# A change to a kernel

A Trainium2 kernel in Tile for eight cores. Each change is traced through the code before it is run; then its result is given, and at the end why.

## The inputs

From the reference program:

~~~python
D_MODEL = 1024
BATCH = 1
SEQ = 256
DEPTH = 2
D_FF = 2816
A_GROUPS = 4
A_GROUP_DIM = 128
A_WIDTH = A_GROUPS * A_GROUP_DIM
SGU_CHUNK = 128
B_HEADS = 8
HEAD_DIM = 64
B_WIDTH = B_HEADS * HEAD_DIM
MIX_WIDTH = A_WIDTH + B_WIDTH
IN_WIDTH = 2 * A_WIDTH + 3 * B_WIDTH
DILATED_BRANCHES = ((128, 1), (512, 4), (2048, 16))
HALF_STEPS = 64
ATT_BLOCK = 64
ROPE_THETA = 10000.0
POOL_WINDOWS = (2, 4, 8, 16)
POOL_GROUP_DIM = D_MODEL // len(POOL_WINDOWS)
N_EVEN = (DEPTH + 1) // 2
N_ODD = DEPTH // 2
RMS_EPS = 1e-6
NEG_BIG = -1e30
kernel_name = 'hybrid_sgu_dilated_pool_encoder'
_drawn_inputs = setup_float32
def setup_float32(seed: int = 0) -> dict:
    key = jax.random.key(0)
    ks = jax.random.split(key, 20)
    def nrm(k, shape, sc):
        return jax.random.normal(k, shape, jnp.float32) * sc
    def gain(k, shape):
        return 1.0 + 0.02 * jax.random.normal(k, shape, jnp.float32)
    return {
        'x': nrm(ks[0], (BATCH, SEQ, D_MODEL), 1.0),
        'ffn1_norm': gain(ks[1], (DEPTH, D_MODEL)),
        'ffn1_w_gate': nrm(ks[2], (DEPTH, D_MODEL, D_FF), D_MODEL ** -0.5),
        'ffn1_w_up': nrm(ks[3], (DEPTH, D_MODEL, D_FF), D_MODEL ** -0.5),
        'ffn1_w_down': nrm(ks[4], (DEPTH, D_FF, D_MODEL), D_FF ** -0.5),
        'mix_norm': gain(ks[5], (DEPTH, D_MODEL)),
        'even_w_in': nrm(ks[6], (N_EVEN, D_MODEL, IN_WIDTH), D_MODEL ** -0.5),
        'sgu_norm': gain(ks[7], (N_EVEN, A_GROUPS, A_GROUP_DIM)),
        'sgu_w_spatial': nrm(ks[8], (N_EVEN, A_GROUPS, SGU_CHUNK, SGU_CHUNK), SGU_CHUNK ** -0.5),
        'sgu_b_spatial': 1.0 + 0.1 * jax.random.normal(ks[9], (N_EVEN, A_GROUPS, SGU_CHUNK), jnp.float32),
        'attn_q_norm': gain(ks[10], (N_EVEN, HEAD_DIM)),
        'attn_k_norm': gain(ks[11], (N_EVEN, HEAD_DIM)),
        'even_w_out': nrm(ks[12], (N_EVEN, MIX_WIDTH, D_MODEL), MIX_WIDTH ** -0.5),
        'pool_w_group': nrm(ks[13], (N_ODD, len(POOL_WINDOWS), POOL_GROUP_DIM, POOL_GROUP_DIM), POOL_GROUP_DIM ** -0.5),
        'pool_scale': gain(ks[14], (N_ODD, D_MODEL)),
        'ffn2_norm': gain(ks[15], (DEPTH, D_MODEL)),
        'ffn2_w_gate': nrm(ks[16], (DEPTH, D_MODEL, D_FF), D_MODEL ** -0.5),
        'ffn2_w_up': nrm(ks[17], (DEPTH, D_MODEL, D_FF), D_MODEL ** -0.5),
        'ffn2_w_down': nrm(ks[18], (DEPTH, D_FF, D_MODEL), D_FF ** -0.5),
    }
def setup_float32(seed=0):
    import zlib
    import numpy as np
    out = dict(_drawn_inputs(seed))
    spreads = {}
    factors = {'ffn1_norm': 4.648,
     'mix_norm': 2.925,
     'sgu_norm': 7.097,
     'attn_q_norm': 8.0,
     'attn_k_norm': 8.0,
     'pool_scale': 5.034,
     'ffn2_norm': 6.144}
    for name, (base, spread) in spreads.items():
        noise = np.random.default_rng([zlib.crc32(name.encode()), seed]).standard_normal(out[name].shape)
        drawn = base * np.exp(spread * noise) if base else spread * noise
        out[name] = __import__('jax').numpy.asarray(drawn.astype(out[name].dtype))
    for name, factor in factors.items():
        out[name] = (out[name] * factor).astype(out[name].dtype)
    return out
def setup_inputs():
    return {k: jnp.asarray(v).astype(jnp.bfloat16) for k, v in setup_float32(0).items()}
~~~

## The kernel

This version passes the check below. Parts that the changes do not touch are left out, as marked.

~~~python
import math
import numpy as np
import ml_dtypes
import concourse.bass as bass
from concourse import mybir
BF = mybir.dt.bfloat16
F32 = mybir.dt.float32
ALU = mybir.AluOpType
ACTF = mybir.ActivationFunctionType
G = [list(range(8))]
SPLIT_R = {("f0", 1), ("m0", 0)}
ALL = ("core_a", "core_b", "hbm")
D = 1024
S = 256
FF = 352
EPS = 1e-6
WINDOWS = (2, 4, 8, 16)
TA = 120
TQ = 68
TB = 2 * TQ
MS = ((0, 128), (128, 128), (256, 96))
def input_shard_spec():
# ... lines 23 to 34 left out
def _attn_bias():
    i = np.arange(S)[:, None]
    j = np.arange(S)[None, :]
    c = np.zeros((S, S))
    for dil in (1, 4, 16):
        c += ((i - j) % dil == 0) & (np.abs(i - j) <= 64 * dil)
    b = np.where(c > 0, 8.0 * np.log(np.maximum(c, 1)), -1e30).astype(np.float32)
    return b.reshape(2, 128, S).transpose(1, 0, 2).copy()
def _rope():
    pos = np.arange(S, dtype=np.float32)
    inv = (10000.0 ** (-np.arange(0, 64, 2, dtype=np.float32) / 64)).astype(np.float32)
    ang = (pos[:, None] * inv[None, :]).astype(np.float32)
    ang = np.concatenate([ang, ang], -1)
    cos, sin = np.cos(ang), np.sin(ang)
    sin[:, :32] *= -1
    t = np.stack([cos, sin], 1).astype(np.float32)
    return t.reshape(2, 128, 2, 64).transpose(1, 0, 2, 3).copy()
def _pool_tables():
    T = np.zeros((4, S, S), np.float32)
    for g, win in enumerate(WINDOWS):
        lo = win // 2
        hi = win - 1 - lo
        for t in range(S):
            a, b = max(t - lo, 0), min(t + hi + 1, S)
            T[g, a:b, t] += 1.0 / (b - a)
            T[g, t, t] -= 1.0
    return T.astype(ml_dtypes.bfloat16)
def kernel(tc, ins, outs):
    nc = tc.nc
    out = outs[0]
    vec, act, pool, pe, sp = nc.vector, nc.scalar, nc.gpsimd, nc.tensor, nc.sync
    bias_t = nc.inline_tensor(_attn_bias(), name="attn_bias")
    rope_t = nc.inline_tensor(_rope(), name="rope_tab")
    pool_t = nc.inline_tensor(_pool_tables(), name="pool_tab")
    ident_t = nc.inline_tensor(np.eye(128, dtype=ml_dtypes.bfloat16), name="ident_bf")
    ET = mybir.EngineType
    with (
        tc.sbuf_pool(name="w", bufs=1) as wp,
        tc.sbuf_pool(name="x", bufs=1) as xp,
        tc.sbuf_pool(name="t", bufs=3) as tp,
        tc.psum_pool(name="pg", bufs=2) as pgu,
        tc.psum_pool(name="pd", bufs=1) as pdn,
        tc.psum_pool(name="pm", bufs=3) as pms,
        tc.psum_pool(name="pf", bufs=1) as pfl,
        tc.manual_schedule(engines={ET.PE, ET.DVE, ET.Activation, ET.Pool, ET.SP}),
    ):
        def W(shape, name, dt=BF):
            return wp.tile(shape, dt, name=name)
        def after(ins, *deps):
            for d in deps:
                tc.add_manual_dep(ins.ins, d.ins.name, mybir.DependencyInfo(mybir.DependencyClass.Sync, mybir.DependencyReason.DATA), reason="pace")
# ... lines 86 to 103 left out
        sp.dma_start(out=xtok[:, 0, :], in_=ins["x"][0, 0:128, :])
        act.dma_start(out=ident[:], in_=ident_t[:, :])
        act.dma_start(out=gr0[:], in_=ins["ffn1_norm"][0, :].rearrange("(k p) -> k p", p=128))
        def table(func):
            act.activation(dummy[:], neghalf[:], func)
# ... lines 109 to 165 left out
        chunk_i = iter(chunks)
        def release(n, dep):
            for j in range(n):
                c = next(chunk_i, None)
                if c is None:
                    return
                d = sp.dma_start(out=c[0], in_=c[1])
                if j == 0:
                    after(d, dep)
        agx, ssg, rcv = {}, {}, {}
        for st in ("f0", "m0", "f1", "f2", "m1", "f3"):
            for h in range(2):
                last = (st, h) == ("f3", 1)
                if st != "f0":
                    agx[st, h] = xp.tile([128, 8, TB if last else 128], BF, name=f"agx_{st}{h}")
                    ssg[st, h] = xp.tile([TQ, 8, 2] if last else [128, 8, 1], F32, name=f"ssg_{st}{h}")
                if st != "m1" and not last:
                    rcv[st, h] = xp.tile([128, 2, 8, 64] if (st, h) in SPLIT_R else [128, 8, 128], BF, name=f"rcv_{st}{h}")
        rcvl = [xp.tile([128, 8, TQ], BF, name=f"rcvl{q}") for q in range(2)]
        fin = [xp.tile([128, 8, 128], BF, name="fin0")] + [xp.tile([TQ, 8, 128], BF, name=f"fin1{q}") for q in range(2)]
        shared = [t[:] for t in (*agx.values(), *ssg.values(), *rcv.values(), *rcvl, *fin)]
        def xa(st, h, k):
            return agx[st, h][:, k, :]
        xl = xp.tile([128, TB], F32, name="xl")
        xres = [xp.tile([128, 128], F32, name="xres0")[:], xl[:, 128 - TA:]]
# ... lines 191 to 195 left out
        psw = pfl.tile([128, 512], F32, name="psf")
        for i in range(6):
            pe.matmul(psw[:], warm[:, 0:128], warm[:], start=True, stop=True)
        def rstd(ss_ap, n, name, cols=1):
            m = tp.tile([128, cols], F32, name=f"ms_{name}")
            if n == 1:
                vec.tensor_scalar(out=m[:], in0=ss_ap, scalar1=EPS, scalar2=None, op0=ALU.add)
            else:
                vec.tensor_scalar(out=m[:], in0=ss_ap, scalar1=1.0 / n, scalar2=EPS, op0=ALU.mult, op1=ALU.add)
            r = tp.tile([128, cols], F32, name=f"r_{name}")
            pool.tensor_tensor(out=r[:], in0=m[:], in1=neghalf[:].to_broadcast([128, cols]), op=ALU.pow)
            return m, r
        rts, mss = {}, {}
        def rt_step(st, h):
            m = tp.tile([128, 1], F32, name="ms_rtok")
            j = tp.tile([128, 8], F32, name="ssj")
            vec.tensor_tensor_reduce(out=j[:], in0=ssg[st, h][:, :, 0], in1=ones8[:], scale=1.0 / D, scalar=EPS, op0=ALU.mult, op1=ALU.add, accum_out=m[:])
            r = tp.tile([128, 1], F32, name="r_rtok")
            pool.tensor_tensor(out=r[:], in0=m[:], in1=neghalf[:], op=ALU.pow)
            mss[st, h], rts[st, h] = m, r
        psg = pms.tile([128, 8], BF, name="psm")
        pe.transpose(psg[:], gr0[:], ident[0:8, 0:8])
        vec.tensor_copy(out=gT0[:], in_=psg[:])
        vec.tensor_copy(out=identf[:], in_=ident[:])
        vec.tensor_scalar(out=ident2[:], in0=ident[:], scalar1=2.0, scalar2=None, op0=ALU.mult)
        x0 = [xp.tile([128, 8, 128], BF, name=f"x0{h}") for h in range(2)]
        def x_tr(h, psT):
            for k in range(8):
                pe.transpose(psT[k // 4][:, k % 4, :], xtok[:, h, k * 128:(k + 1) * 128], ident[:])
        def x_evac(h, psT):
# ... lines 226 to 230 left out
            junk = tp.tile([128, D], BF, name="junk")
            ss0 = tp.tile([128, 1], F32, name="ss0")
# ... lines 233 to 237 left out
        pA = [pms.tile([128, 4, 128], BF, name="psm") for _ in range(2)]
# ... lines 239 to 242 left out
        def rope_tables():
            for h in range(2):
                def r(c, a, b):
                    return rope[:, h, c, a:b].unsqueeze(1).to_broadcast([128, 2, b - a])
                pool.tensor_tensor(out=gc[:, h], in0=qkn[:], in1=r(0, 0, 64), op=ALU.mult)
                pool.tensor_tensor(out=gs[:, h, :, 0:32], in0=qkn[:, :, 32:64], in1=r(1, 0, 32), op=ALU.mult)
                pool.tensor_tensor(out=gs[:, h, :, 32:64], in0=qkn[:, :, 0:32], in1=r(1, 32, 64), op=ALU.mult)
        with tc.collective(replica_groups=G, shared_outs=shared, sems=56) as cc:
            sem_i = iter(cc.sems)
            def allgather(dst, src, pat):
                s = next(sem_i)
                inc = cc.remote_dma_broadcast_einops(dst, src, remote_sem=s, repeat=pat)
                cc.wait_inc(s, inc, acquire=[dst])
            def alltoall(dst, src):
                s = next(sem_i)
                inc = cc.remote_dma_broadcast_einops(dst, src, remote_sem=s, rearrange="R p S f -> S p R f")
                cc.wait_inc(s, inc, acquire=[dst])
            last_evac = [None]
            def evac(ps2, st, h, rel=0):
                snd = tp.tile([128, 8, 128], BF, name="snd")
                vec.tensor_copy(out=snd[:, 0:4, :], in_=ps2[0][:])
                i = act.copy(out=snd[:, 4:8, :], in_=ps2[1][:])
                alltoall(rcv[st, h][:], snd[:])
                last_evac[0] = i
                release(rel, i)
            def evac_split(ps2, st, h):
                for q in range(2):
                    t = slice(q * 64, q * 64 + 64)
                    snd = tp.tile([128, 8, 64], BF, name="snds")
                    vec.tensor_copy(out=snd[:, 0:4, :], in_=ps2[0][:, :, t])
                    last_evac[0] = act.copy(out=snd[:, 4:8, :], in_=ps2[1][:, :, t])
                    alltoall(rcv[st, h][:, q], snd[:])
            class Tail:
                def __init__(self, st, nst, h, half, rel):
                    self.a = (st, nst, h, half, rel)
                def red1(self):
                    st, nst, h, half, rel = self.a
                    self.ps = pms.tile([128, 128], F32, name="psm")
                    pe.matmul(self.ps[:], (ident2 if half else identf)[:], xres[h], start=True, stop=False)
                def red2(self):
                    st, nst, h, half, rel = self.a
                    for r in range(8):
                        pe.matmul(self.ps[:], ident[:], rcv[st, h][:, r, :], start=False, stop=(r == 7))
                def red(self):
                    self.red1()
                    self.red2()
                def sx(self, send=True):
                    st, nst, h, half, rel = self.a
                    c = gcol[nst]
                    sx = tp.tile([128, 128], BF, name="sx")
                    i = vec.tensor_scalar(out=sx[:], in0=self.ps[:], scalar1=(gTh if half else gT)[:, c:c + 1], scalar2=None, op0=ALU.mult)
                    self.sxt, self.sxi = sx, i
                    if send:
                        self.send()
                def send(self):
                    st, nst, h, half, rel = self.a
                    allgather(agx[nst, h][:], self.sxt[:], "R p f -> S p R f")
                    release(rel[0], self.sxi)
                def xr(self):
                    st, nst, h, half, rel = self.a
                    vec.tensor_scalar(out=xres[h], in0=self.ps[:], scalar1=0.5 if half else 1.0, scalar2=None, op0=ALU.mult)
                def sq(self, src=None):
                    st, nst, h, half, rel = self.a
                    self.sqt = tp.tile([128, 128], BF, name="sq")
                    if src is None:
                        act.activation(self.sqt[:], self.ps[:], ACTF.Square, scale=0.5 if half else 1.0)
                    else:
                        act.activation(self.sqt[:], src, ACTF.Square)
                def t1(self):
                    self.red()
                    self.sx()
                    self.sq()
                    self.xr()
                def t1s(self):
                    self.red()
                    self.sq()
                    self.sx(False)
                    self.xr()
                def pre(self):
                    h, c = self.a[2], gcol[self.a[1]]
                    self.xg = tp.tile([128, 128], F32, name="xg")
                    pool.tensor_scalar(out=self.xg[:], in0=xres[h], scalar1=gT[:, c:c + 1], scalar2=None, op0=ALU.mult)
                def ta(self):
                    st, nst, h, half, rel = self.a
                    c = gcol[nst]
                    self.ps = pms.tile([128, 128], F32, name="psm")
                    for r in range(8):
                        pe.matmul(self.ps[:], ident[:], rcv[st, h][:, r, :], start=(r == 0), stop=(r == 7))
                    sx = tp.tile([128, 128], BF, name="sx")
                    i = vec.scalar_tensor_tensor(out=sx[:], in0=self.ps[:], scalar=(gTh if half else gT)[:, c:c + 1], in1=self.xg[:], op0=ALU.mult, op1=ALU.add)
                    allgather(agx[nst, h][:], sx[:], "R p f -> S p R f")
                    release(rel[0], i)
                def tb(self):
                    st, nst, h, half, rel = self.a
                    vec.scalar_tensor_tensor(out=xres[h], in0=self.ps[:], scalar=0.5 if half else 1.0, in1=xres[h], op0=ALU.mult, op1=ALU.add)
                def tc(self):
                    self.sq(xres[self.a[2]])
                def t2(self):
                    st, nst, h, half, rel = self.a
                    ps = pms.tile([128, 1], F32, name="psm")
                    pe.matmul(ps[:], self.sqt[:], ones_bf[:, 0:1], start=True, stop=True)
                    s1 = tp.tile([128, 1], F32, name="s1")
                    i = act.copy(out=s1[:], in_=ps[:])
                    allgather(ssg[nst, h][:], s1[:], "R p f -> S p R f")
                    release(rel[1], i)
            class TailS(Tail):
                def red1(self):
                    st, nst, h, half, rel = self.a
                    self.ps = [pms.tile([128, 64], F32, name="psm") for _ in range(2)]
                    self.sxt = tp.tile([128, 128], BF, name="sx")
                    self.sqt = tp.tile([128, 128], BF, name="sq")
                    for q in range(2):
                        pe.matmul(self.ps[q][:], (ident2 if half else identf)[:], xres[h][:, q * 64:q * 64 + 64], start=True, stop=False)
                def red2(self):
                    st, nst, h, half, rel = self.a
                    for q in range(2):
                        for r in range(8):
                            pe.matmul(self.ps[q][:], ident[:], rcv[st, h][:, q, r, :], start=False, stop=(r == 7))
                def sx(self, send=True):
                    st, nst, h, half, rel = self.a
                    c = gcol[nst]
                    for q in range(2):
                        self.sxi = vec.tensor_scalar(out=self.sxt[:, q * 64:q * 64 + 64], in0=self.ps[q][:], scalar1=(gTh if half else gT)[:, c:c + 1], scalar2=None, op0=ALU.mult)
                        if send:
                            self.sendq(q)
                def sendq(self, q):
                    st, nst, h, half, rel = self.a
                    allgather(agx[nst, h][:, :, q * 64:q * 64 + 64], self.sxt[:, q * 64:q * 64 + 64], "R p f -> S p R f")
                def send(self):
                    self.sendq(0)
                    self.sendq(1)
                def sq(self):
                    st, nst, h, half, rel = self.a
                    for q in range(2):
                        act.activation(self.sqt[:, q * 64:q * 64 + 64], self.ps[q][:], ACTF.Square, scale=0.5 if half else 1.0)
                def xr(self):
                    st, nst, h, half, rel = self.a
                    for q in range(2):
                        vec.tensor_scalar(out=xres[h][:, q * 64:q * 64 + 64], in0=self.ps[q][:], scalar1=0.5 if half else 1.0, scalar2=None, op0=ALU.mult)
            def fill(n, w=512):
                ps = pfl.tile([128, 512], F32, name="psf")
                for _ in range(n):
                    pe.matmul(ps[:, 0:w], warm[:, 0:128], warm[:, 0:w], start=True, stop=True)
            class Glu:
                def __init__(self, rt, hT):
                    self.rt, self.hT, self.h = rt, hT, {}
                def mul(self, m, gate, up):
                    pm = MS[m][1]
                    sg = tp.tile([128, 128], F32, name="sg")
                    act.activation(sg[:, :pm], gate, ACTF.Silu, scale=self.rt[:])
                    hh = tp.tile([128, 128], BF, name="hh")
                    self.i = vec.scalar_tensor_tensor(out=hh[:, :pm], in0=up, scalar=self.rt[:], in1=sg[:, :pm], op0=ALU.mult, op1=ALU.mult)
                    self.h[m] = hh
                def tr(self, m, eng):
                    pm = MS[m][1]
                    ps = pms.tile([128, 128], BF, name="psm")
                    pe.transpose(ps[:pm, :], self.h[m][:, :pm], ident[:])
                    (vec.tensor_copy if eng is vec else act.copy)(out=self.hT[:pm, m, :], in_=ps[:pm, :])
            class Down:
                def __init__(self, wd, hT, last, ps=None):
                    self.wd, self.hT, self.last = wd, hT, last
                    self.ps = ps or [pdn.tile([128, 4, 128], F32, name=f"psd{i}") for i in range(2)]
                def k(self, k, i, js=range(4)):
                    pm = MS[k][1]
                    if self.last:
                        pe.matmul(self.ps[i][:].rearrange("p a b -> p (a b)"), self.hT[:pm, k, :], self.wd[:pm, k, i * 512:(i + 1) * 512], start=(k == 0), stop=(k == 2))
                    else:
                        for j in js:
                            c = (4 * i + j) * 128
                            pe.matmul(self.ps[i][:, j, :], self.wd[:pm, k, c:c + 128], self.hT[:pm, k, :], start=(k == 0 and j == 0), stop=(k == 2), skip_group_check=True)
            def ffn_half(st, i, h, hooks, rel, last=False, late=False):
                wgu, wd = ffw[i][:2]
                hT = tp.tile([128, 3, 128], BF, name="hT")
                def hook(n):
                    for f in hooks.get(n, ()):
                        f()
                g = None
                for m, (mo, pm) in enumerate(MS):
                    if m == 2:
                        gp, up = pgu.tile([128, 128], F32, name="psgu"), pfl.tile([128, 128], F32, name="psf")
                        for q, ps in ((0, gp), (1, up)):
                            for k in range(8):
                                pe.matmul(ps[:, :pm], xa(st, h, k), wgu[:, k, q, mo:mo + pm], start=(k == 0), stop=(k == 7))
                                if q == 0:
                                    hook((m, k))
                            if q == 0:
                                hook("g2")
                                if not late:
                                    g.tr(1, vec)
                        gate, up = gp[:, :pm], up[:, :pm]
                    else:
                        ps = pgu.tile([128, 2, 128], F32, name="psgu")
                        for k in range(8):
                            pe.matmul(ps[:, :, :pm], xa(st, h, k), wgu[:, k, :, mo:mo + pm], start=(k == 0), stop=(k == 7))
                            hook((m, k))
                            if k == 3 and m == 0:
                                if (st, h) not in rts:
                                    rt_step(st, h)
                                g = Glu(rts[st, h], hT)
                        gate, up = ps[:, 0, :pm], ps[:, 1, :pm]
                    if m == 1:
                        g.tr(0, vec)
                    g.mul(m, gate, up)
                hook("m2")
                d = Down(wd, hT, last)
                d.k(0, 0)
                if late:
                    g.tr(1, vec)
                d.k(0, 1)
                hook("d00")
                if not late:
                    d.k(1, 0)
                hook("d0")
                g.tr(2, vec)
                if late:
                    d.k(1, 0)
                d.k(1, 1)
                hook("d1")
                d.k(2, 0)
                d.k(2, 1)
                hook("d2")
                if (st, h) in SPLIT_R:
                    evac_split(d.ps, st, h)
                else:
                    evac(d.ps, st, h, rel)
                hook("post")
            pB = [pdn.tile([128, 4, 128], BF, name=f"psd{i}") for i in range(2)]
            x_tr(1, pB)
            x_evac(1, pB)
            wgu, wd = ffw[0][:2]
            pf = [[pgu.tile([128, FF], F32, name="psgu") for _ in range(2)], [pms.tile([128, FF], F32, name="psm"), pfl.tile([128, FF], F32, name="psf")]]
            def f0_gu(h, c, ks=(0, 1)):
                for k in (2 * c + e for e in ks):
                    for q in range(2):
                        pe.matmul(pf[h][q][:], x0[h][:, k, :], wgu[:, k, q, :], start=(k == 0), stop=(k == 7))
            gl = [Glu(rts["f0", h], tp.tile([128, 3, 128], BF, name="hT")) for h in range(2)]
            def f0_mul(h, m):
                mo, pm = MS[m]
                gl[h].mul(m, pf[h][0][:, mo:mo + pm], pf[h][1][:, mo:mo + pm])
            f0_gu(0, 0)
            f0_gu(0, 1)
            f0_gu(1, 0)
            px = pdn.tile([128, 264], BF, name="psd0")
# ... lines 486 to 505 left out
            f0_mul(1, 1)
            dA = Down(wd, gl[0].hT, False)
            dA.k(0, 0)
            dA.k(0, 1)
            f0_mul(1, 2)
            table(ACTF.Gelu)
            dA.k(1, 0)
            dA.k(1, 1)
# ... lines 514 to 517 left out
            gl[1].tr(2, vec)
            evac(dA.ps, "f0", 0)
            dB = Down(wd, gl[1].hT, False, [pgu.tile([128, 4, 128], F32, name="psgu") for _ in range(2)])
            for k in range(3):
                dB.k(k, 0)
                dB.k(k, 1)
            evac_split(dB.ps, "f0", 1)
            rope_tables()
            tA, tB = Tail("f0", "m0", 0, True, (0, 0)), TailS("f0", "m0", 1, True, (0, 14))
            qT = [xp.tile([64, 128], F32, name=f"qT{h}") for h in range(2)]
            kT = [xp.tile([64, 128], F32, name=f"kT{h}") for h in range(2)]
            vv = [xp.tile([128, 64], BF, name=f"vv{h}") for h in range(2)]
            fr = [{"ab": xp.tile([128, 128], BF, name=f"ab{h}")} for h in range(2)]
            def m0_qkv(h):
                psz = pgu.tile([128, 128], F32, name="psgu")
                for k in range(8):
                    pe.matmul(psz[:], xa("m0", h, k), wz[:, k, 256:384], start=(k == 0), stop=(k == 7))
                ssq = tp.tile([128, 2], F32, name="ssq")
                fr[h].update(psz=psz, ssq=ssq)
            def m0_uv(h, ks=range(8)):
                if "psu" not in fr[h]:
                    fr[h]["psu"] = pdn.tile([128, 256], F32, name=f"psd{h}")
                for k in ks:
                    pe.matmul(fr[h]["psu"][:], xa("m0", h, k), wz[:, k, 0:256], start=(k == 0), stop=(k == 7))
            def m0_cp(h):
                qk = tp.tile([128, 2, 64], F32, name="qk")
                act.copy(out=qk[:], in_=fr[h]["psz"][:].rearrange("p (a b) -> p a b", a=2))
                fr[h]["qk"] = qk
            def m0_rope(h):
                qk, ssq = fr[h]["qk"], fr[h]["ssq"]
                ra = tp.tile([128, 2, 64], F32, name="ra")
                rbb = tp.tile([128, 2, 64], F32, name="rbb")
                sqs = tp.tile([128, 2, 64], F32, name="sqs")
# ... lines 551 to 553 left out
                mq = tp.tile([128, 2], F32, name="mq")
                vec.scalar_tensor_tensor(out=mq[:], in0=mss["m0", h][:].to_broadcast([128, 2]), scalar=EPS, in1=ssq[:], op0=ALU.mult, op1=ALU.add)
                rq = tp.tile([128, 2], F32, name="rq")
# ... lines 557 to 563 left out
            def m0_qk(h):
                ra, rq = fr[h]["ra"], fr[h]["rq"]
                qkb = tp.tile([128, 2, 64], F32, name="qkb")
                vec.tensor_tensor(out=qkb[:], in0=ra[:], in1=rq[:].unsqueeze(2).to_broadcast([128, 2, 64]), op=ALU.mult)
                fr[h]["qkb"] = qkb
            def m0_qkT(h):
                for j, dst in ((1, kT), (0, qT)):
                    pst = pms.tile([64, 128], F32, name="psm")
                    pe.transpose(pst[:], fr[h]["qkb"][:, j, :], identf[:])
                    (vec.tensor_copy if h else act.copy)(out=dst[h][:], in_=pst[:])
            def m0_gv(h):
                ug = tp.tile([128, 192], F32, name="ug")
                act.activation(ug[:], fr[h]["psu"][:, 0:192], ACTF.Gelu, scale=rts["m0", h][:])
                fr[h]["ug"] = ug
            def m0_vv(h):
                act.activation(vv[h][:], fr[h]["psu"][:, 192:256], ACTF.Copy, scale=rts["m0", h][:])
            def m0_sgu1(h):
                ug = fr[h]["ug"]
                gsq = tp.tile([128, 128], F32, name="gsq")
                ssv = tp.tile([128, 1], F32, name="ssv")
                vec.scalar_tensor_tensor(out=gsq[:], in0=ug[:, 64:192], scalar=1.0 / 128, in1=ug[:, 64:192], op0=ALU.mult, op1=ALU.mult, accum_out=ssv[:])
                _, fr[h]["rg"] = rstd(ssv[:], 1, "rg")
                ugs = tp.tile([128, 64], F32, name="ugs")
                pool.tensor_tensor(out=ugs[:], in0=ug[:, 64:128], in1=sgn[:], op=ALU.mult)
                fr[h]["ugs"] = ugs
            def m0_sgu2(h):
                gvn = tp.tile([128, 64], BF, name="gvn")
                act.activation(gvn[:], fr[h]["ugs"][:], ACTF.Copy, scale=fr[h]["rg"][:])
                psx = pms.tile([128, 64], F32, name="psm")
                pe.matmul(psx[:], wspT[:], gvn[:], start=True, stop=True)
                fr[h]["psx"] = psx
            def m0_sgu3(h):
                mx = tp.tile([128, 64], F32, name="mx")
                act.activation(mx[:], fr[h]["psx"][:], ACTF.Identity, bias=gT[:, 6:7])
                pool.tensor_tensor(out=fr[h]["ab"][:, 0:64], in0=mx[:], in1=fr[h]["ug"][:, 0:64], op=ALU.mult)
            def m0_mm(h, j):
                if "pss" not in fr[h]:
                    fr[h]["pss"] = pgu.tile([128, S], F32, name="psgu")
                pe.matmul(fr[h]["pss"][:, j * 128:(j + 1) * 128], qT[h][:], kT[j][:], start=True, stop=True, skip_group_check=True)
            def m0_score(h):
                pss = fr[h]["pss"]
                sm = tp.tile([128, S], F32, name="sm")
                nm = tp.tile([128, 1], F32, name="nm")
                vec.tensor_tensor_reduce(out=sm[:], in0=pss[:], in1=abias[:, h, :], scale=-0.125, scalar=3e38, op0=ALU.add, op1=ALU.min, accum_out=nm[:])
                den = tp.tile([128, 1], F32, name="den")
                p = tp.tile([128, S], BF, name="p")
                act.activation(p[:], sm[:], ACTF.Exp, bias=nm[:], scale=-1.0, accum_out=den[:])
                fr[h].update(p=p, den=den)
            def m0_pT(h):
                rd = tp.tile([128, 1], F32, name="rd")
                vec.reciprocal(rd[:], fr[h]["den"][:])
                pT = tp.tile([128, 2, 128], BF, name="pT")
                pst = pms.tile([128, 2, 128], BF, name="psm")
                for j in range(2):
                    pe.transpose(pst[:, j, :], fr[h]["p"][:, j * 128:(j + 1) * 128], ident[:])
                vec.tensor_copy(out=pT[:], in_=pst[:])
                fr[h].update(pT=pT, rd=rd)
            def m0_o(h):
                pso = pms.tile([128, 64], F32, name="psm")
                for j in range(2):
                    pe.matmul(pso[:], fr[h]["pT"][:, j, :], vv[j][:], start=(j == 0), stop=(j == 1))
                vec.tensor_scalar(out=fr[h]["ab"][:, 64:128], in0=pso[:], scalar1=fr[h]["rd"][:], scalar2=None, op0=ALU.mult)
            def m0_abT(h):
                psa = pms.tile([128, 128], BF, name="psm")
                pe.transpose(psa[:], fr[h]["ab"][:], ident[:])
                abT = tp.tile([128, 128], BF, name="abT")
                vec.tensor_copy(out=abT[:], in_=psa[:])
                fr[h]["abT"] = abT
            def m0_out(h, send=True):
                ps2 = [pdn.tile([128, 4, 128], F32, name=f"psd{i}") for i in range(2)]
                for j in range(8):
                    pe.matmul(ps2[j // 4][:, j % 4, :], wo[:, j * 128:(j + 1) * 128], fr[h]["abT"][:], start=True, stop=True)
                if send:
                    (evac if h else evac_split)(ps2, "m0", h)
                return ps2
            tA.red1()
            tB.red1()
            tA.red2()
            tA.sx()
            tA.sq()
            tB.red2()
            fill(2)
            tB.sx()
            tA.xr()
            tA.t2()
            tB.sq()
            tB.xr()
            tB.t2()
            wspT = W([128, 128], "wspT")
            psw = pms.tile([128, 128], BF, name="psm")
            pe.transpose(psw[:], wsp[:], ident[:])
            act.copy(out=wspT[:], in_=psw[:])
            m0_qkv(0)
            rt_step("m0", 0)
            rt_step("m0", 1)
            m0_cp(0)
            m0_rope(0)
# ... lines 661 to 670 left out
            m0_qkT(0)
            table(ACTF.Exp)
            fill(3)
            m0_sgu1(0)
            m0_qk(1)
# ... lines 676 to 680 left out
            m0_mm(1, 1)
            fill(1)
            m0_sgu2(0)
            m0_score(0)
            m0_sgu3(0)
            m0_score(1)
            fill(1)
            m0_pT(0)
            fill(1)
            m0_o(0)
            m0_pT(1)
            m0_sgu2(1)
            m0_sgu3(1)
            fill(1)
            m0_abT(0)
            fill(1)
            m0_out(0)
            table(ACTF.Silu)
            tA, tB = TailS("m0", "f1", 0, False, (0, 4)), Tail("m0", "f1", 1, False, (3, 0))
            tA.red1()
            m0_o(1)
            fill(1)
            m0_abT(1)
            fill(2)
            tA.red2()
            tA.sx()
            tA.sq()
            tA.xr()
            ps2 = m0_out(1, False)
            tA.t2()
            evac(ps2, "m0", 1)
            fill(1)
            ffn_half("f1", 1, 0, {(0, 3): [tB.pre], (1, 7): [tB.ta], "g2": [tB.tb], "m2": [tB.tc], "d0": [tB.t2], "post": [lambda: rt_step("f1", 1)]}, 4, late=True)
            tA = Tail("f1", "f2", 0, True, (1, 0))
            ffn_half("f1", 1, 1, {(0, 3): [tA.pre], (2, 1): [tA.ta], "g2": [tA.tb], "m2": [tA.tc], "d0": [tA.t2], "post": [lambda: rt_step("f2", 0)]}, 4)
            tB = Tail("f1", "f2", 1, True, (1, 0))
            ffn_half("f2", 2, 0, {(0, 3): [tB.pre], (2, 1): [tB.ta], "g2": [tB.tb], "m2": [tB.tc], "d0": [tB.t2], "post": [lambda: rt_step("f2", 1)]}, 4)
            tA, tB = Tail("f2", "m1", 0, True, (0, 1)), Tail("f2", "m1", 1, True, (0, 0))
            pgi = pidp // 2 * 2
            zs = [xp.tile([128, 128], BF, name=f"zs{h}") for h in range(2)]
            psz = {}
            xg = [xp.tile([128, 128], F32, name="xgm0"), xp.tile([128, TB], F32, name="xgm1")]
            gg = W([128, 1], "gg", F32)
            vec.tensor_tensor(out=gg[:], in0=gT[:, 5:6], in1=gT[:, 3:4], op=ALU.mult)
            def m1_z(h):
                psz[h] = pms.tile([128, 128], F32, name="psm")
                for k in range(2):
                    pe.matmul(psz[h][:], agx["m1", h][:, bass.ds(pgi + k, 1), :].rearrange("p o f -> p (o f)"), wpl[:, k, :], start=(k == 0), stop=(k == 1))
            def m1_zs(h):
                if ("m1", h) not in rts:
                    rt_step("m1", h)
                vec.tensor_scalar(out=zs[h][:], in0=psz[h][:], scalar1=rts["m1", h][:], scalar2=None, op0=ALU.mult)
            def m1_xg(h):
                pool.tensor_scalar(out=xg[h][:], in0=xl[:] if h else xres[0], scalar1=gT[:, 3:4], scalar2=None, op0=ALU.mult)
            def m1_edge():
                pool.tensor_copy(out=xl[:, 0:128 - TA], in_=xres[0][:, TA:128])
            m1 = {}
            def m1_pool(h):
                n = TB if h else 128
                ps = pms.tile([128, n], F32, name="psm")
                for j in range(h + 1):
                    pe.matmul(ps[:], zs[j][:], ptab[:, j, TA:S] if h else ptab[:, j, 0:128], start=(j == 0), stop=(j == h))
                sx = tp.tile([128, n], BF, name="sxm")
                vec.scalar_tensor_tensor(out=sx[:], in0=ps[:], scalar=gg[:], in1=xg[h][:], op0=ALU.mult, op1=ALU.add)
                allgather(agx["f3", h][:], sx[:], "R p f -> S p R f")
                m1[h] = ps
            def m1_xr(h):
                x = xl[:] if h else xres[0]
                vec.scalar_tensor_tensor(out=x, in0=m1[h][:], scalar=gT[:, 5:6], in1=x, op0=ALU.mult, op1=ALU.add)
                sq = tp.tile([128, TB if h else 128], BF, name="sqm")
                act.activation(sq[:], x, ACTF.Square)
                m1["sq", h] = sq
            def m1_ss(h):
                if h:
                    ps = pms.tile([TQ, 2], F32, name="psm")
                    for q in range(2):
                        pe.matmul(ps[:, q:q + 1], m1["sq", h][:, q * TQ:q * TQ + TQ], ones_bf[:, 0:1], start=True, stop=True, skip_group_check=True)
                    s1 = tp.tile([TQ, 2], F32, name="s1l")
                else:
                    ps = pms.tile([128, 1], F32, name="psm")
                    pe.matmul(ps[:], m1["sq", h][:], ones_bf[:, 0:1], start=True, stop=True)
                    s1 = tp.tile([128, 1], F32, name="s1")
                i = act.copy(out=s1[:], in_=ps[:])
                allgather(ssg["f3", h][:], s1[:], "R p f -> S p R f")
                if h == 0:
                    release(1, i)
            rb = xp.tile([128, TB], F32, name="rb")
            def f3_rb():
                m = tp.tile([TQ, 2], F32, name="ms_l")
                vec.tensor_reduce(out=m[:], in_=ssg["f3", 1][:].rearrange("p r q -> p q r"), op=ALU.add, axis=mybir.AxisListType.X)
                vec.tensor_scalar(out=m[:], in0=m[:], scalar1=1.0 / D, scalar2=EPS, op0=ALU.mult, op1=ALU.add)
                r = tp.tile([TQ, 2], F32, name="r_l")
                pool.tensor_tensor(out=r[:], in0=m[:], in1=neghalf[0:TQ].to_broadcast([TQ, 2]), op=ALU.pow)
                dg = tp.tile([TQ, 2, TQ], F32, name="dg")
                vec.tensor_tensor(out=dg[:], in0=identf[0:TQ, 0:TQ].unsqueeze(1).to_broadcast([TQ, 2, TQ]), in1=r[:].unsqueeze(2).to_broadcast([TQ, 2, TQ]), op=ALU.mult)
                ps = pms.tile([128, TB], F32, name="psm")
                pe.matmul(ps[:], onesf[:], dg[:].rearrange("p q t -> p (q t)"), start=True, stop=True)
                act.copy(out=rb[:], in_=ps[:])
            ffn_half("f2", 2, 1, {(0, 3): [tA.pre, tB.pre], (2, 1): [tA.ta], "g2": [tA.tb], "m2": [tA.tc, m1_edge, lambda: m1_xg(0)], "d00": [tA.t2], "d2": [lambda: m1_z(0), lambda: rt_step("m1", 0)]}, 1)
            fill(4)
            m1_zs(0)
            m1_pool(0)
            m1_xr(0)
            fill(4)
            m1_ss(0)
            tB.ta()
            tB.tb()
            tB.tc()
            xt = {}
            def f3_xt(h):
                ps = pms.tile([128, 128], F32, name="psm")
                pe.transpose(ps[:], xres[h], identf[:])
                xt[h] = xp.tile([128, 128], F32, name=f"xt{h}")
                vec.tensor_copy(out=xt[h][:], in_=ps[:])
            fos = []
            def final0():
                ps = pms.tile([128, 128], F32, name="psm")
                fo = tp.tile([128, 128], BF, name="fo")
                for r in range(8):
                    pe.matmul(ps[:], ident[:], rcv["f3", 0][:, r, :], start=(r == 0), stop=(r == 7))
                vec.scalar_tensor_tensor(out=fo[:], in0=ps[:], scalar=0.5, in1=xt[0][:], op0=ALU.mult, op1=ALU.add)
                allgather(fin[0][:], fo[:], "R p f -> S p R f")
            def final1():
                pss = [pms.tile([TQ, 128], F32, name="psm") for _ in range(2)]
                for q in range(2):
                    pe.matmul(pss[q][:], xl[:, q * TQ:q * TQ + TQ], ident2[:], start=True, stop=False)
                fill(3)
                for q in range(2):
                    fo = tp.tile([TQ, 128], BF, name="fol")
                    for r in range(8):
                        pe.matmul(pss[q][:], rcvl[q][:, r, :], ident[:], start=False, stop=(r == 7))
                    fos.append(vec.tensor_scalar(out=fo[:], in0=pss[q][:], scalar1=0.5, scalar2=None, op0=ALU.mult))
                    allgather(fin[1 + q][:], fo[:], "R p f -> S p R f")
            def store(lo, n, t, dep=None):
                d = sp.dma_start(out=out[0, lo:lo + n, :], in_=t[0:n].rearrange("p r f -> p (r f)"))
                if dep:
                    after(d, dep)
            def f3_second(hooks):
                wgu, wd = ffw[3][:2]
                hT = xp.tile([128, 3, TB], BF, name="hTl")
                def hook(n):
                    for f in hooks.get(n, ()):
                        f()
                rbb = rb[:].unsqueeze(1).to_broadcast([128, 2, TB])
                for m, (mo, pm) in enumerate(MS):
                    sg = tp.tile([128, TB], F32, name="sgl")
                    gu = tp.tile([128, 2, TB], F32, name="gul")
                    if m == 2:
                        gp, up = pgu.tile([128, TB], F32, name="psgu"), pms.tile([128, TB], F32, name="psm")
                        for q, ps in ((0, gp), (1, up)):
                            for k in range(8):
                                pe.matmul(ps[:pm, :], wgu[:, k, q, mo:mo + pm], agx["f3", 1][:, k, :], start=(k == 0), stop=(k == 7))
                            if q == 0:
                                hook((m, 0))
                        vec.tensor_tensor(out=gu[:pm, 0], in0=gp[:pm], in1=rb[:pm], op=ALU.mult)
                        act.activation(sg[:pm], gu[:pm, 0], ACTF.Silu)
                        vec.tensor_tensor(out=sg[:pm], in0=sg[:pm], in1=rb[:pm], op=ALU.mult)
                        vec.tensor_tensor(out=hT[:pm, m, :], in0=up[:pm], in1=sg[:pm], op=ALU.mult)
                        continue
                    ps = pgu.tile([128, 2, TB], F32, name="psgu")
                    for k in range(8):
                        for q in range(2):
                            pe.matmul(ps[:pm, q, :], wgu[:, k, q, mo:mo + pm], agx["f3", 1][:, k, :], start=(k == 0 and q == 0), stop=(k == 7), skip_group_check=True)
                        hook((m, k))
                    vec.tensor_tensor(out=gu[:pm], in0=ps[:pm], in1=rbb[:pm], op=ALU.mult)
                    act.activation(sg[:pm], gu[:pm, 0], ACTF.Silu)
                    vec.tensor_tensor(out=hT[:pm, m, :], in0=gu[:pm, 1], in1=sg[:pm], op=ALU.mult)
                b = [pdn.tile([128, 3, TB], F32, name="psd0"), pdn.tile([128, 3, TB], F32, name="psd1"), pfl.tile([128, 2, TB], F32, name="psf")]
                for k, (_, pm) in enumerate(MS):
                    for j in range(8):
                        pe.matmul(b[j // 3][:, j % 3, :], wd[:pm, k, j * 128:j * 128 + 128], hT[:pm, k, :], start=(k == 0 and j % 3 == 0), stop=(k == 2), skip_group_check=True)
                    hook(k)
                for q in range(2):
                    t = slice(q * TQ, q * TQ + TQ)
                    snd = tp.tile([128, 8, TQ], BF, name="sndl")
                    vec.tensor_copy(out=snd[:, 0:3, :], in_=b[0][:, :, t])
                    act.copy(out=snd[:, 3:6, :], in_=b[1][:, :, t])
                    vec.tensor_copy(out=snd[:, 6:8, :], in_=b[2][:, :, t])
                    alltoall(rcvl[q][:], snd[:])
            ffn_half("f3", 3, 0, {(0, 5): [tB.t2, lambda: m1_xg(1)], (1, 1): [lambda: f3_xt(0)], (1, 6): [lambda: m1_z(1), lambda: rt_step("m1", 1)],
                                  (2, 0): [lambda: m1_zs(1)], "d0": [lambda: m1_pool(1), lambda: m1_xr(1)], "d2": [lambda: m1_ss(1)]}, 0, last=True, late=True)
            f3_second({(0, 7): [f3_rb], (2, 0): [final0]})
            final1()
            store(0, TA, fin[0], fos[1])
            for q in range(2):
# ... lines 866 to 868 left out
~~~

## The check

Each version is built for the chip and then run in the instruction-level simulator with its race detector on. The run must end, and the outputs must be finite and agree with the reference within bounds. A version can fail by a data race, a semaphore race, a deadlock, NaN or inf, wrong values, a read of memory that it has not written, or a refusal by the build. The simulator fills memory that was never written with NaN and refuses most reads of bytes that still belong to an earlier tile. Tile gives a tile its slot at its first write; tiles of one tag take their slots in the order in which the code first writes them, while other ready work may be reordered; a deadlock over slots is found when the kernel is built.

## Change 1, to the kernel above

~~~diff
--- before.py
+++ after.py
@@ -8,7 +8,7 @@
 ALU = mybir.AluOpType
 ACTF = mybir.ActivationFunctionType
 G = [list(range(8))]
-SPLIT_R = {("f0", 1), ("m0", 0)}
+SPLIT_R = {("f0", 1), ("m0", 0), ("f2", 1)}
 ALL = ("core_a", "core_b", "hbm")
 D = 1024
 S = 256
@@ -425,7 +425,9 @@
                                 pe.matmul(ps[:, :pm], xa(st, h, k), wgu[:, k, q, mo:mo + pm], start=(k == 0), stop=(k == 7))
                                 if q == 0:
                                     hook((m, k))
-                            if q == 0:
+                            if q:
+                                hook("u2")
+                            else:
                                 hook("g2")
                                 if not late:
                                     g.tr(1, vec)
@@ -715,7 +717,7 @@
             ffn_half("f1", 1, 1, {(0, 3): [tA.pre], (2, 1): [tA.ta], "g2": [tA.tb], "m2": [tA.tc], "d0": [tA.t2], "post": [lambda: rt_step("f2", 0)]}, 4)
             tB = Tail("f1", "f2", 1, True, (1, 0))
             ffn_half("f2", 2, 0, {(0, 3): [tB.pre], (2, 1): [tB.ta], "g2": [tB.tb], "m2": [tB.tc], "d0": [tB.t2], "post": [lambda: rt_step("f2", 1)]}, 4)
-            tA, tB = Tail("f2", "m1", 0, True, (0, 1)), Tail("f2", "m1", 1, True, (0, 0))
+            tA, tB = Tail("f2", "m1", 0, True, (0, 1)), TailS("f2", "m1", 1, True, (0, 1))
             pgi = pidp // 2 * 2
             zs = [xp.tile([128, 128], BF, name=f"zs{h}") for h in range(2)]
             psz = {}
@@ -741,9 +743,11 @@
                 for j in range(h + 1):
                     pe.matmul(ps[:], zs[j][:], ptab[:, j, TA:S] if h else ptab[:, j, 0:128], start=(j == 0), stop=(j == h))
                 sx = tp.tile([128, n], BF, name="sxm")
-                vec.scalar_tensor_tensor(out=sx[:], in0=ps[:], scalar=gg[:], in1=xg[h][:], op0=ALU.mult, op1=ALU.add)
+                i = vec.scalar_tensor_tensor(out=sx[:], in0=ps[:], scalar=gg[:], in1=xg[h][:], op0=ALU.mult, op1=ALU.add)
                 allgather(agx["f3", h][:], sx[:], "R p f -> S p R f")
                 m1[h] = ps
+                if h == 0:
+                    release(1, i)
             def m1_xr(h):
                 x = xl[:] if h else xres[0]
                 vec.scalar_tensor_tensor(out=x, in0=m1[h][:], scalar=gT[:, 5:6], in1=x, op0=ALU.mult, op1=ALU.add)
@@ -760,10 +764,8 @@
                     ps = pms.tile([128, 1], F32, name="psm")
                     pe.matmul(ps[:], m1["sq", h][:], ones_bf[:, 0:1], start=True, stop=True)
                     s1 = tp.tile([128, 1], F32, name="s1")
-                i = act.copy(out=s1[:], in_=ps[:])
+                act.copy(out=s1[:], in_=ps[:])
                 allgather(ssg["f3", h][:], s1[:], "R p f -> S p R f")
-                if h == 0:
-                    release(1, i)
             rb = xp.tile([128, TB], F32, name="rb")
             def f3_rb():
                 m = tp.tile([TQ, 2], F32, name="ms_l")
@@ -776,16 +778,18 @@
                 ps = pms.tile([128, TB], F32, name="psm")
                 pe.matmul(ps[:], onesf[:], dg[:].rearrange("p q t -> p (q t)"), start=True, stop=True)
                 act.copy(out=rb[:], in_=ps[:])
-            ffn_half("f2", 2, 1, {(0, 3): [tA.pre, tB.pre], (2, 1): [tA.ta], "g2": [tA.tb], "m2": [tA.tc, m1_edge, lambda: m1_xg(0)], "d00": [tA.t2], "d2": [lambda: m1_z(0), lambda: rt_step("m1", 0)]}, 1)
-            fill(4)
+            ffn_half("f2", 2, 1, {(0, 3): [tA.pre], (2, 1): [tA.ta], "g2": [tA.tb], "m2": [tA.tc, m1_edge, lambda: m1_xg(0)], "d00": [tA.t2], "d2": [lambda: m1_z(0), lambda: rt_step("m1", 0)]}, 0)
+            fill(3)
             m1_zs(0)
             m1_pool(0)
             m1_xr(0)
-            fill(4)
+            tB.red1()
+            fill(2)
             m1_ss(0)
-            tB.ta()
-            tB.tb()
-            tB.tc()
+            tB.red2()
+            tB.sq()
+            tB.sx()
+            tB.xr()
             xt = {}
             def f3_xt(h):
                 ps = pms.tile([128, 128], F32, name="psm")
@@ -804,7 +808,7 @@
                 pss = [pms.tile([TQ, 128], F32, name="psm") for _ in range(2)]
                 for q in range(2):
                     pe.matmul(pss[q][:], xl[:, q * TQ:q * TQ + TQ], ident2[:], start=True, stop=False)
-                fill(3)
+                fill(5)
                 for q in range(2):
                     fo = tp.tile([TQ, 128], BF, name="fol")
                     for r in range(8):
@@ -826,7 +830,7 @@
                     sg = tp.tile([128, TB], F32, name="sgl")
                     gu = tp.tile([128, 2, TB], F32, name="gul")
                     if m == 2:
-                        gp, up = pgu.tile([128, TB], F32, name="psgu"), pms.tile([128, TB], F32, name="psm")
+                        gp, up = (pms.tile([128, TB], F32, name="psm") for _ in range(2))
                         for q, ps in ((0, gp), (1, up)):
                             for k in range(8):
                                 pe.matmul(ps[:pm, :], wgu[:, k, q, mo:mo + pm], agx["f3", 1][:, k, :], start=(k == 0), stop=(k == 7))
@@ -855,11 +859,11 @@
                     snd = tp.tile([128, 8, TQ], BF, name="sndl")
                     vec.tensor_copy(out=snd[:, 0:3, :], in_=b[0][:, :, t])
                     act.copy(out=snd[:, 3:6, :], in_=b[1][:, :, t])
-                    vec.tensor_copy(out=snd[:, 6:8, :], in_=b[2][:, :, t])
+                    (act.copy if q else vec.tensor_copy)(out=snd[:, 6:8, :], in_=b[2][:, :, t])
                     alltoall(rcvl[q][:], snd[:])
-            ffn_half("f3", 3, 0, {(0, 5): [tB.t2, lambda: m1_xg(1)], (1, 1): [lambda: f3_xt(0)], (1, 6): [lambda: m1_z(1), lambda: rt_step("m1", 1)],
-                                  (2, 0): [lambda: m1_zs(1)], "d0": [lambda: m1_pool(1), lambda: m1_xr(1)], "d2": [lambda: m1_ss(1)]}, 0, last=True, late=True)
-            f3_second({(0, 7): [f3_rb], (2, 0): [final0]})
+            ffn_half("f3", 3, 0, {(0, 2): [tB.t2, lambda: m1_xg(1)], (1, 4): [lambda: m1_z(1), lambda: rt_step("m1", 1)], (1, 7): [lambda: m1_zs(1)],
+                                  "u2": [lambda: m1_pool(1)], "d0": [lambda: m1_xr(1)], "d1": [lambda: m1_ss(1)], "d2": [lambda: f3_xt(0)]}, 0, last=True, late=True)
+            f3_second({(1, 2): [f3_rb], (2, 0): [final0]})
             final1()
             store(0, TA, fin[0], fos[1])
             for q in range(2):
~~~

### Trace

1. The hunks, in order.
 - `SPLIT_R` gains `("f2", 1)`: `rcv["f2", 1]` becomes `[128, 2, 8, 64]` and `evac_split` sends it.
 - `ffn_half` gains a hook `"u2"` after the up matmuls of m = 2.
 - `tB` for f2→m1 becomes `TailS` with release counts (0, 1).
 - `m1_pool(0)` now holds the `release(1, i)` that `m1_ss(0)` loses.
 - The f2 second half drops `tB.pre`, its rel goes 1→0, and fills change (tag `psf`). `ta/tb/tc` become `red1`, `red2`, `sq`, `sx`, `xr` around `m1_ss(0)` (tag `psm`).
 - `final1` uses `fill(5)`.
 - In `f3_second`, `gp` moves from `psgu` to `psm`, and the last copy of `b[2]` goes to the scalar engine for q = 1.
 - Hooks of the f3 first half move; `f3_rb` moves from (0, 7) to (1, 2) of `f3_second`.

2. Do the shapes of the split f2 tail agree? `evac_split` writes `rcv[st, h][:, q]`, i.e. `[128, 8, 64]` for q = 0 and 1, from `snds` of that shape. `TailS.red2` reads `rcv[st, h][:, q, r, :]`, `[128, 64]`, into `self.ps[q]` `[128, 64]`. `xres[1]` is `xl[:, 8:136]`, so q = 0 takes columns 8–71 and q = 1 takes 72–135. The eight-core sum arrives on top of `ident2` times x, that is 2x, and `xr` scales by 0.5, giving x + 0.5·sum. The removed `ta`/`tb` computed x + 0.5·ps. The values agree. `TailS.sq(self)` takes no `src`, and the new call passes none.

3. Are there enough semaphores? Printed takes before the change: f0 1 + 2, its tails 2 + 3, m0 2 + 1, its tails 3 + 2, f1 with its tails 1 + 2 + 1 + 2, f2 with its tails 1 + 2 + 1 + 2, m1 4, f3 1 + 2, finals 3. That is 38. The split send adds one and the split gather adds one, so 40 of `sems=56`. The margin of 16 is comfortable.

4. Does m1 see both halves of the split gather? Two gathers write columns 0–63 and 64–127 of `agx["m1", 1]`, and each has `cc.wait_inc(s, inc, acquire=[dst])`. `m1_z(1)` reads `agx["m1", h][:, bass.ds(pgi + k, 1), :]`, all 128 columns, so it depends on both. It runs at (1, 4), after the sends were issued. Ordered.

5. Can the three `psm` slots lock up around `tB.red1`? First writes run: `psz[0]`, the pool tile `m1[0]`, `tB.ps[0]`, `tB.ps[1]`, the `m1_ss(0)` tile. `psz[0]` is freed by `m1_zs(0)` and `m1[0]` by `m1_xr(0)`, both issued before `tB.red1()`. With `ps[0]` and `ps[1]` open, `m1_ss(0)` needs one more slot, and the slot of `m1[0]` serves. Its operand `sqm` comes from the scalar engine, issued earlier too. The next tile, that of `tB.t2` at (0, 2), can take the slot of the `m1_ss(0)` tile, which is freed by its `act.copy`, issued before `tB.sq` and so before the f3 call. No cycle. Each open group sits in its own bank, so the start flags do not clear one another; the Trainium skill's PSUM page makes that zero region the whole bank.

6. Is the moved release late for its data? The f2 tail's releases were tA.t2 1, evac 1, `m1_ss(0)` 1; now they are tA.t2 1, `m1_pool(0)` 1, `tB.t2` 1. The count is kept at three, while the last one moves to (0, 2) of the f3 first half. Which weight slice that chunk carries lies in left-out `ffn_chunks`; the step rests there without a guess.

7. Do the f3 first-half hooks keep producers before consumers? `tB.t2` at (0, 2) precedes `rt_step("m1", 1)` at (1, 4). `m1_z(1)` at (1, 4) precedes `m1_zs(1)` at (1, 7). `m1_pool(1)` at "u2" needs `zs[0]`, `zs[1]` and `xg[1]`; `m1_xg(1)` was issued at (0, 2) after `tB.xr`. `m1_xr(1)` at "d0" and `m1_ss(1)` at "d1" follow. `f3_xt(0)` at "d2" reads `xres[0]` after `m1_xr(0)` and comes before `final0`. The chain is in order.

8. Do `gp` and `up` in `psm` collide with `final0`? First writes in m = 2: `gp`, then at (2, 0) the `final0` tile, then `up`. That is three tiles on three slots. The earlier holders are read by copies already issued, so `up` finds a slot. The moved copy of `b[2]` is PSUM to SBUF on the scalar engine, a legal pair, and `fill(5)` reuses `psf` after `b[2]` is read.

9. Who writes `rb` before its first read, now that `f3_rb` is at (1, 2)? The tile is `rb = xp.tile([128, TB], F32, name="rb")`, and its only writer in the printed code is `act.copy(out=rb[:], in_=ps[:])` at the end of `f3_rb`. The readers are in `f3_second`.
 Trip m = 0: 16 matmuls over k = 0..7, with `hook((0, k))`. The dictionary is now `{(1, 2): [f3_rb], (2, 0): [final0]}`, so all eight hooks do nothing, including (0, 7). Immediately after the loop comes `vec.tensor_tensor(out=gu[:pm], in0=ps[:pm], in1=rbb[:pm], op=ALU.mult)`, where `rbb` is a broadcast view of `rb`. Nothing has written `rb`.
 Trip m = 1: k = 0, 1, 2, then `f3_rb` runs, and the copy writes `rb` for the first time. The multiply of m = 1 and those of m = 2 see good values.

10. Could the scheduler put the write in front of that read? Dependencies follow traced order: the m = 0 multiply is traced first, so the later copy is a write after a read and must follow it. `f3_rb` also queues its own Vector instructions behind that multiply, and the Trainium skill describes the Vector queue as strict FIFO. No earlier call of `f3_rb` exists: the removed `(0, 7): [f3_rb]` was the only one, and it sat just before the multiply. The diff does not delay the m = 0 evacuation past (1, 2). So every core reads 136 fp32 values per partition of a tile that has had no write, on every schedule.

11. Weighing: shapes, semaphore count, slots and the moved m1 hooks hold as printed; the chunk release remains unseen. The m = 0 multiply with unwritten `rb` is certain and independent of timing. It would be met as a read of never-written memory, ahead of any NaN carried from it through `Silu` into `hT`. A build-time objection to reading a tile that has no slot is the less likely face of the same fault. The forecast is a failure by that read.

Verdict before the run: it reads memory that it has not written, or goes out of bounds (chance of passing: 4 in 100).

### Result

The version read memory that it had not written, or went out of bounds.

~~~text
concourse.bass_interp.WorkerFailure: Worker process crashed during simulation: 2 (exit code 1), 4 (exit code 1), 6 (exit code 1)
Worker 2 raised RuntimeError: Attempt to read data for sbuf tensor rb_1208 (id: 229) accessed memory that's uninitialized
(The other workers' errors are in this exception's `raised`, and on stderr.)
~~~

## Trying a fix

Step 9 found it: worker 2's uninitialized `rb_1208` is the tile `rb`, read by the m = 0 multiply while `f3_rb` waits for hook (1, 2). The repair must write `rb` first; hook (0, 7) is the last one before that multiply.

~~~diff
--- before.py
+++ after.py
@@ -864,5 +864,5 @@
             ffn_half("f3", 3, 0, {(0, 2): [tB.t2, lambda: m1_xg(1)], (1, 4): [lambda: m1_z(1), lambda: rt_step("m1", 1)], (1, 7): [lambda: m1_zs(1)],
                                   "u2": [lambda: m1_pool(1)], "d0": [lambda: m1_xr(1)], "d1": [lambda: m1_ss(1)], "d2": [lambda: f3_xt(0)]}, 0, last=True, late=True)
-            f3_second({(1, 2): [f3_rb], (2, 0): [final0]})
+            f3_second({(0, 7): [f3_rb], (2, 0): [final0]})
             final1()
             store(0, TA, fin[0], fos[1])
~~~

Hook (0, 7) traces the copy into all of `rb` before any multiply, so each read waits for a write. Its `psm` tile is freed by that copy before `gp`, the `final0` tile and `up` need the three slots. Worker 2 had reached the `rb` read, so a stall in the moved releases or m1 hooks is unlikely. Among the parts left untested are the `b[2]` copy on the scalar engine and `fill(5)`; neither shows a fault. Chance of passing: 91 in 100.

The patched version passed the check.

The run confirms that no read of `rb` comes before its write; the patched version was not run on a chip. The patch cures the fault. It gives up one part of the change, the later place of `f3_rb`, whose matmul again comes before those of m = 1; the rest stays. The split f2 tail, the moved releases, `fill(5)` and the scalar-engine copy of `b[2]` passed together, and no run tested one alone.

## Why change 1 failed

The rule comes from the code's order and the message: the bytes that a Vector instruction reads from an SBUF tile, as from `rb` here, must be written by an instruction traced before it. Before the change, `(0, 7): [f3_rb]` ran just before the first multiply and protected it. A chip would be harmed too, though this was not run: it would scale the first 128 gate and up columns by leftover bytes instead of the reciprocal root mean square.

The trace in hindsight. The forecast was right. Step 9 decided it by running trip m = 0 with the new hook keys, and step 10 closed the way out by reordering. Recounted: 38 semaphores before and 40 after, of 56; 16 matmuls in trip m = 0; `xl` columns 8–71 and 72–135; three releases on both sides. The result settles the doubt in step 11: the build accepted the read, and the simulator refused it. Step 6 rested on left-out code and said so (it names `ffn_chunks`; the printed lines show only `chunks`); the patched version keeps that release order, and the check did not object to it.

To carry over. When the code that writes a tile is moved later, find the first read of the bytes it writes and check that the write still comes before it; for a hook in an unrolled loop, that read may sit in an earlier trip than the new key.
